# A change to a kernel

A Trainium2 kernel in Tile. Each change is traced through the code before it is run; then its result is given, and at the end why.

## The inputs

From the reference program:

~~~python
D_MODEL = 1024
BATCH = 1
SEQ = 1024
DEPTH = 1
PLE_DIM = 256
D_FF = 2816
SSM_GROUP_CH = 16
SSM_GROUPS = 32
D_SSM = SSM_GROUPS * SSM_GROUP_CH
SSM_STATE = 64
GMLP_HEADS = 8
GMLP_HEAD_DIM = 64
D_GMLP = GMLP_HEADS * GMLP_HEAD_DIM
CHUNK = 128
D_IN = D_SSM + 2 * D_GMLP + 2 * D_MODEL
LN_EPS = 1e-5
DEEPNORM_ALPHA = (2.0 * DEPTH) ** 0.25
DEEPNORM_BETA = (8.0 * DEPTH) ** -0.25
kernel_name = "hybrid_s5_gmlp_macaron_deepnorm"
_first_inputs = setup_inputs
_narrow_inputs = setup_inputs
~~~

The reference program's inputs, by name, type and shape:

~~~text
x: float32 [1, 1024, 1024]
p: float32 [1, 1, 1024, 256]
ffn1_w_in: float32 [1, 1024, 5632]
ffn1_w_out: float32 [1, 2816, 1024]
ln1_g: float32 [1, 1024]
ln1_b: float32 [1, 1024]
mix_w_in: float32 [1, 1024, 3584]
ssm_lambda_re: float32 [1, 32, 64]
ssm_lambda_im: float32 [1, 32, 64]
ssm_log_dt: float32 [1, 32]
ssm_b_re: float32 [1, 32, 64, 16]
ssm_b_im: float32 [1, 32, 64, 16]
ssm_c_re: float32 [1, 32, 16, 64]
ssm_c_im: float32 [1, 32, 16, 64]
ssm_d: float32 [1, 512]
ssm_glu_w: float32 [1, 512, 512]
ssm_glu_b: float32 [1, 512]
gmlp_ln_g: float32 [1, 512]
gmlp_ln_b: float32 [1, 512]
gmlp_w_s: float32 [1, 8, 128, 128]
gmlp_b_s: float32 [1, 8, 128]
up_a: float32 [1, 512, 1024]
up_b: float32 [1, 512, 1024]
mix_w_out: float32 [1, 1024, 1024]
ln2_g: float32 [1, 1024]
ln2_b: float32 [1, 1024]
ffn2_w_in: float32 [1, 1024, 5632]
ffn2_w_out: float32 [1, 2816, 1024]
ln3_g: float32 [1, 1024]
ln3_b: float32 [1, 1024]
ple_w_proj: float32 [1, 256, 1024]
ple_w_gate: float32 [1, 1024, 1024]
~~~

## The kernel

This version passes the check below. Parts that the changes do not touch are left out, as marked.

~~~python
import math
from contextlib import ExitStack
import concourse.bass as bass
import concourse.tile as tile
from concourse import mybir
from concourse.masks import make_identity
from concourse._compat import with_exitstack
F32 = mybir.dt.float32
F32R = mybir.dt.float32r
I32 = mybir.dt.int32
AF = mybir.ActivationFunctionType
ALU = mybir.AluOpType
PSUM = bass.MemoryType.PSUM
DRAM = bass.MemoryType.DRAM
P = 128
T = 1024
D = 1024
NT = T // P
KD = D // P
FF = 2816
NF = FF // P
HT = T // 2
HK = KD // 2
# ... lines 24 to 27 left out
NCK = T // QS
DS = NG * CH
HEADS = 8
HD = 64
CHUNK = 128
EPS = 1e-5
ALPHA = 2.0 ** 0.25
WBUFS = 5
# ... lines 36 to 45 stand in the diff
    nc = tc.nc
    DVE, ACT, POOL, PE = nc.vector, nc.scalar, nc.gpsimd, nc.tensor
    def pool(name, bufs=1, side="left", **kw):
        return tc.tile_pool(name=name, bufs=bufs, side=side, **kw)
    const = ctx.enter_context(pool("const"))
    wraw_p = ctx.enter_context(pool("wraw", RAWBUFS))
    wsp_p = ctx.enter_context(pool("wsp", WBUFS))
    ps = ctx.enter_context(tc.tile_pool(name="ps", bufs=6, space=PSUM))
    pst = ctx.enter_context(tc.tile_pool(name="pst", bufs=2, space=PSUM))
    dram = ctx.enter_context(tc.tile_pool(name="dram", bufs=1, space=DRAM))
    def bank(name):
        return ps.tile([P, 512], F32, name=name, tag="mm")
    def tbank(name):
        return pst.tile([P, 512], F32, name=name, tag="tr")
    def split(hi, lo, src):
        ACT.copy(out=hi, in_=src)
        DVE.tensor_sub(out=lo, in0=src, in1=hi.bitcast(F32))
    pe_us = [0.0]
    put_off = []
    def defer(us, key, fn):
        put_off.append((pe_us[0] + us, key, fn))
# ... lines 67 to 74 left out
    def tick():
        run_due(lambda e: e[0] <= pe_us[0])
    def need_all():
        run_due(lambda e: True)
    def need(*keys):
        run_due(lambda e: e[1] in keys)
    jobs, job_at = [], {}
    made = {}
    def add_job(key, kind, raws):
        job_at[key] = len(jobs)
        jobs.append((key, kind, raws))
    def add_unit(key, pieces):
        add_job(key, "unit", [pieces])
    def cols(w, c0, n):
        return w[:, c0:c0 + n].rearrange("(k p) c -> p k c", p=P)
    w1i, w1o = t["ffn1_w_in"][0], t["ffn1_w_out"][0]
    w2i, w2o = t["ffn2_w_in"][0], t["ffn2_w_out"][0]
# ... lines 92 to 104 stand in the diff
        for si in range(len(sweeps)):
            if si:
                order = order[-WBUFS:] + order[:-WBUFS]
# ... lines 108 to 114 stand in the diff
    for m in range(KD):
        for nm, c0 in (("ga", 3 * DS), ("gb", 3 * DS + D)):
            add_unit((nm, m), [(0, 1024, cols(wm, c0 + m * P, P))])
    for q in range(2):
        add_unit(("gl", q), [(0, 1024, t["ssm_glu_w"][0][q * 256:(q + 1) * 256, :].rearrange("(k p) c -> p k c", p=P))])
# ... lines 120 to 126 stand in the diff
                                      .rearrange("(k p) c -> p k c", p=P))])
        add_unit(("pp", dh), [(0, 1024, wpp[:, dh * 512:(dh + 1) * 512].rearrange("(k p) c -> p k c", p=P))])
    loads = [(ji, pieces) for ji, (_, _, raws) in enumerate(jobs) for pieces in raws]
    first_load, n_loads = [], 0
    for _, _, raws in jobs:
        first_load.append(n_loads)
        n_loads += len(raws)
    loaded, g_loaded = [], {}
    phase = {}
    def load_raws(upto):
        while len(loaded) <= min(upto, len(loads) - 1):
            i = len(loaded)
            ji, pieces = loads[i]
            raw = wraw_p.tile([P, 1024], F32, name=f"wr{i}", tag="raw")
# ... lines 141 to 145 left out
            loaded.append(raw)
    def load_g(ji):
        key, kind, _ = jobs[ji]
        if kind == "out" and ji not in g_loaded and key[0] in phase:
            nm, _, si, f = key
            tts = phase[nm]["sweeps"][si]
            g = phase[nm]["graw"].tile([P, 3 * P], F32, name=f"gr_{nm}_{si}_{f}", tag="graw")
            i = 0
            while i < len(tts):
# ... lines 155 to 157 left out
                nc.sync.dma_start(out=g[:, i * P:(i + n) * P], in_=phase[nm]["g_d"][f][:, tts[i] * P:(tts[i] + n) * P])
# ... lines 159 to 161 left out
    def make_jobs(upto, loading=True):
        while n_made[0] <= min(upto, len(jobs) - 1):
            i = n_made[0]
            key, kind, raws = jobs[i]
            if kind in ("pair", "pre") and kind not in phase or kind == "out" and key[0] not in phase:
                return
            li = first_load[i]
            load_raws(li + len(raws) - 1)
            if kind in ("pair", "pre"):
                bs = pair_tiles(i, phase["pre" if kind == "pre" else "pair"][1])
                if raws:
                    for _ in pair_steps(i, loaded[li], loaded[li + 1], bs):
                        pass
                for b, d in zip(bs, pre_d[key[-1]] if kind == "pre" or not raws else ()):
                    for x in range(2):
                        if kind == "pre":
                            nc.gpsimd.dma_start(out=d[x], in_=b[x].bitcast(F32))
# ... lines 179 to 184 stand in the diff
                w, (o_nm, f) = None, (key[0], key[-1])
                if raws or kind == "out" and order_of(key).index(f) >= WBUFS:
                    w = (wsp_p.tile([P, 1024], F32R, name=f"wh{i}", tag="hi"),
                         wsp_p.tile([P, 1024], F32R, name=f"wl{i}", tag="lo"))
                    on_chip[o_nm, f] = w
                made[key] = on_chip[o_nm, f]
                if raws:
                    split(*w, loaded[li])
# ... lines 193 to 195 left out
                elif w:
                    for x in range(2):
                        nc.sync.dma_start(out=w[x].bitcast(F32), in_=mo_d[f][x])
                if kind == "out":
                    load_g(i)
                    g, ph = g_loaded.pop(i), phase[key[0]]
                    gh = ph["ghl"].tile([P, 3 * P], F32R, name=f"gh{i}", tag="gh")
                    gl = ph["ghl"].tile([P, 3 * P], F32R, name=f"gl{i}", tag="gl")
                    n = len(ph["sweeps"][key[2]]) * P
                    split(gh[:, :n], gl[:, :n], g[:, :n])
                    made[key] += (gh, gl)
            n_made[0] += 1
            upto_l = li + len(raws) - 1 + RAWBUFS
            while loading and len(loaded) <= min(upto_l, len(loads) - 1):
                load_raws(len(loaded))
    order_of = lambda key: out_order[key[0], key[2]]
    pre_d = [[[dram.tile([P, n], F32, name=f"pre{f}_{b}_{x}") for x in range(2)] for b, n in enumerate((1024, 1024, 1024, 512))]
             for f in range(len(PRE_AT))]
    mo_d = [[dram.tile([P, 1024], F32, name=f"mo{f}_{x}") for x in range(2)] for f in range(KD)]
    def pair_tiles(i, sm):
        return [(wsp_p.tile([P, 1024], F32R, name=f"wh{b}{i}", tag="hi"),
                 wsp_p.tile([P, 1024], F32R, name=f"wl{b}{i}", tag="lo")) for b in "ast"] + \
            [(sm.tile([P, 512], F32R, name=f"wh4_{i}", tag="h4"), sm.tile([P, 512], F32R, name=f"wl4_{i}", tag="l4"))]
    def pair_views(bs):
        v = lambda a, o: a[:, o:o + 512].rearrange("p (k c) -> p k c", c=P)
        return {nm: (v(bs[b][0], o), v(bs[b][1], o)) for nm, b, o in
                (("A11", 0, 0), ("A12", 0, 512), ("S1", 1, 0), ("S2", 1, 512), ("S3", 2, 0), ("S4", 2, 512), ("A22", 3, 0))}
    def pair_steps(i, rg, ru, bs):
        sp_ = phase["pair"][0]
        s12 = sp_.tile([P, 1024], F32, name=f"s12_{i}", tag="s")
        s34 = sp_.tile([P, 1024], F32, name=f"s34_{i}", tag="s")
        a11, a12, a21, a22 = rg[:, :512], rg[:, 512:], ru[:, :512], ru[:, 512:]
        s1, s2, s3, s4 = s12[:, :512], s12[:, 512:], s34[:, :512], s34[:, 512:]
        split(*bs[0], rg)
# ... lines 230 to 239 stand in the diff
    def take(key, ahead):
        make_jobs(job_at[key] + ahead)
        return made.pop(key)
    def unit(key, inner):
        hi, lo = take(key, AHEAD)
        v = lambda a: a.rearrange("p (k c) -> p k c", c=inner)
        return v(hi), v(lo)
    ident = const.tile([P, P], F32, name="ident")
    make_identity(nc, ident)
    VEC, n_rows = {}, 2 * CH
    for nm, v in (("lre", t["ssm_lambda_re"][0].rearrange("(t a) p -> t (a p)", a=2)),
                  ("lim", t["ssm_lambda_im"][0].rearrange("(t a) p -> t (a p)", a=2)),
                  *((f"{gb}{i}", t[f"ln{i}_{gb}"][0].rearrange("(k p) -> k p", p=P)) for i in (1, 2, 3) for gb in "gb"),
                  ("bs", t["gmlp_b_s"][0]), ("glu", t["ssm_glu_b"][0].rearrange("(j p) -> j p", p=P))):
        VEC[nm] = (n_rows, v)
        n_rows += v.shape[0]
    vecs = const.tile([P, P], F32, name="vecs")
# ... lines 257 to 264 stand in the diff
        ldt = rows[0:CH, P:P + 2]
        nc.gpsimd.dma_start(out=ldt, in_=t["ssm_log_dt"][0].rearrange("(t a) -> t a", a=2))
        POOL.tensor_copy(out=rows[0:CH, 0:P].rearrange("t (a p) -> t a p", a=2),
                         in_=ldt.unsqueeze(2).to_broadcast([CH, 2, NS]))
        return rows
    def turn_vecs(rows):
        tb = tbank("vecs_t")
        PE.transpose(tb[:, 0:P], rows[:, 0:P], ident)
        ACT.copy(out=vecs, in_=tb[:, 0:P])
    def load_ln(p, g, b, n, nm):
        gt = p.tile([P, n], F32, name=f"lng_{nm}", tag="lng")
        bt = p.tile([P, n], F32, name=f"lnb_{nm}", tag="lnb")
        for i, (w, v) in enumerate(((gt, g), (bt, b))):
            nc.gpsimd.dma_start(out=w, in_=v[0].partition_broadcast(P))
        return gt, bt
    small = ctx.enter_context(pool("small", 3))
    def normalize(y, n, nm):
        nst = n // 512
        st = small.tile([P, 2, 6], F32, name=f"st_{nm}", tag="st")
        for i in range(nst):
            DVE.bn_stats(out=st[:, i, :], in_=y[:, i * 512:(i + 1) * 512])
        mv = small.tile([P, 2], F32, name=f"mv_{nm}", tag="mv")
        DVE.bn_aggr(out=mv, in_=st[:, :nst, :].rearrange("p a b -> p (a b)"))
        r = small.tile([P, 4], F32, name=f"rs_{nm}", tag="rs")
        h, rv, w = r[:, 0:1], r[:, 1:2], r[:, 2:3]
        DVE.tensor_scalar(out=h, in0=mv[:, 1:2], scalar1=EPS, scalar2=0.5, op0=ALU.add, op1=ALU.mult)
        DVE.tensor_scalar(out=rv.bitcast(I32), in0=h.bitcast(I32), scalar1=-0.5,
                          scalar2=float(0x5F3759DF - (1 << 22) - (1 << 31)), op0=ALU.mult, op1=ALU.add)
        for _ in range(3):
            DVE.scalar_tensor_tensor(out=w, in0=rv, scalar=h, in1=rv, op0=ALU.mult, op1=ALU.mult)
            DVE.scalar_tensor_tensor(out=rv, in0=w, scalar=-1.5, in1=rv, op0=ALU.add, op1=ALU.mult)
        DVE.tensor_scalar(out=y, in0=y, scalar1=mv[:, 0:1], scalar2=rv, op0=ALU.subtract, op1=ALU.mult)
    def to_T(src, xh, xl, tt, nm, tmp=None, gbT=None, qs=(0, 1)):
        for q in qs:
            tb = tbank(f"xt_{nm}_{tt}_{q}")
            for i in range(4):
                k = 4 * q + i
                PE.transpose(tb[:, i * P:(i + 1) * P], src[:, k * P:(k + 1) * P], ident)
            if gbT is not None:
                xf = tmp.tile([P, 512], F32, name=f"xf_{nm}_{tt}_{q}", tag="sg")
                for i in range(4):
                    k = 4 * q + i
                    ACT.activation(out=xf[:, i * P:(i + 1) * P], in_=tb[:, i * P:(i + 1) * P], func=AF.Identity,
                                   scale=vec(f"g{gbT}")[:, k:k + 1], bias=vec(f"b{gbT}")[:, k:k + 1])
                tb = xf
            split(xh[:, 4 * q:4 * q + 4, tt * P:(tt + 1) * P], xl[:, 4 * q:4 * q + 4, tt * P:(tt + 1) * P],
                  tb.rearrange("p (k c) -> p k c", c=P))
    halves = {}
    def to_blocks(src, xc, tt, nm, tmp, gbT=None, qs=(0, 1)):
        j, h = tt % 4, tt // 4
        for q in qs:
            tb = tbank(f"xt_{nm}_{tt}_{q}")
            for i in range(4):
                k = 4 * q + i
                PE.transpose(tb[:, i * P:(i + 1) * P], src[:, k * P:(k + 1) * P], ident)
            if q == 0:
                halves[nm, tt] = tmp.tile([P, 1024], F32, name=f"xr_{nm}_{tt}", tag="s")
            xr = halves[nm, tt][:, q * 512:(q + 1) * 512]
            if gbT is None:
# ... lines 324 to 329 left out
            def put(name, x):
                cs = slice(j * P, (j + 1) * P)
                split(xc[name][0][:, :, cs], xc[name][1][:, :, cs], x.rearrange("p (k c) -> p k c", c=P))
            if (h, q) != (1, 0):
                put(("B11", "B21", None, "B22")[2 * h + q], xr)
        if 1 not in qs or h == 0:
            return
        x11, x12, x21, x22 = (halves[nm, j + 4 * h_][:, q_ * 512:(q_ + 1) * 512] for q_ in range(2) for h_ in range(2))
        sub = lambda o, a, b: DVE.tensor_tensor(out=o, in0=a, in1=b, op=ALU.subtract)
        sub(x11, x12, x11)
        put("T1", x11)
        sub(x12, x22, x12)
        sub(x22, x22, x11)
        put("T2", x22)
# ... lines 344 to 361 stand in the diff
            PE.matmul(idle[:, 0:P], lhsT=ident, rhs=ident, start=True, stop=True)
    def mm3(acc, a, b, start, stop):
        (ah, al), (bh, bl) = a, b
        PE.matmul(acc, lhsT=ah, rhs=bh, start=start, stop=False)
        PE.matmul(acc, lhsT=ah, rhs=bl, start=False, stop=False)
        PE.matmul(acc, lhsT=al, rhs=bh, start=False, stop=stop)
        pe_us[0] += 3 * 0.216 * bh.shape[-1] / 512
    def three(acc, terms):
        n = len(terms)
        for i, (a, b) in enumerate(terms):
            tick()
            mm3(acc, a, b, i == 0, i == n - 1)
    def at(w, *ix):
        return w[0][ix], w[1][ix]
    def snake(accs, n, lhs, rhs, done):
        order = list(range(0, n, 2))
        if snaked[0]:
            order.reverse()
        snaked[0] = not snaked[0]
        for q in order:
            for i, acc in enumerate(accs):
                tick()
                for k in (q, q + 1):
                    mm3(acc, lhs(i, k), rhs(k), k == order[0], k == order[-1] + 1)
                if q == order[-1]:
                    done(i, acc)
    snaked = [False]
    def prod(acc, cs, a, b, start, stop):
        for k in range(HK):
            tick()
            (ah, al), (bh, bl) = (x[:, k, :] for x in a), (x[:, k, cs] for x in b)
            for i, (p, q) in enumerate(((ah, bh), (ah, bl), (al, bh))):
                PE.matmul(acc[:, cs], lhsT=p, rhs=q, start=start and k == 0 and i == 0, stop=stop and k == HK - 1 and i == 2,
                          skip_group_check=True)
            pe_us[0] += 3 * 0.233 * bh.shape[-1] / 512
    def hidden(nm, xc, g_d, ep, cut, feed=()):
# ... lines 398 to 400 left out
        for f, cs in [(0, slice(0, cut)), (0, slice(cut, HT))] + [(f, slice(0, HT)) for f in range(1, NF)]:
            if cs.start == 0:
                w, es = take((nm, "h", f), 0), [ep.tile([P, HT], F32, name=f"e{b}_{nm}_{f}", tag=f"e{b}",
                                                        bufs=2 if b < 2 else 1) for b in range(4)]
            b1, b2, b3 = (bank(f"p{b}_{nm}_{f}_{cs.start}") for b in range(3))
            s1, s2, s3, s5 = (e[:, cs] for e in es)
# ... lines 407 to 413 stand in the diff
                prod(acc, cs, w[a], xc[b], start, stop)
            late = bool(feed)
            if not late:
                ahead()
            p(b1, "A11", "B11", True, False)
            ACT.copy(out=s1, in_=b1[:, cs])
            p(b3, "S1", "T1", True, False)
            ACT.copy(out=s5, in_=b3[:, cs])
            p(b1, "S2", "T2", False, False)
# ... lines 423 to 425 left out
            p(b2, "A12", "B21", True, True)
            DVE.tensor_tensor(out=s1, in0=s1, in1=b2[:, cs], op=ALU.add)
            ACT.activation(out=s1, in_=s1, func=AF.Silu)
            p(b1, "S3", "T3", False, False)
            ACT.copy(out=s3, in_=b1[:, cs])
            p(b3, "S4", "B22", False, True)
            DVE.tensor_tensor(out=s2, in0=s2, in1=b3[:, cs], op=ALU.add)
            ACT.activation(out=s2, in_=s2, func=AF.Silu)
            DVE.tensor_tensor(out=s3, in0=s3, in1=s5, op=ALU.add)
            p(b1, "A22", "T4", False, True)
# ... lines 436 to 443 stand in the diff
    def out_phase(nm, n, y_of, after, hook=None):
        sweeps = phase[nm]["sweeps"]
        last = job_at[nm, "o", len(sweeps) - 1, out_order[nm, len(sweeps) - 1][-1]]
        def operands(si, f):
            i = job_at[nm, "o", si, f]
            return take((nm, "o", si, f), min(AHEAD, max(last - i, 0)))
        for si, tts in enumerate(sweeps):
            po = {(tt, dh): bank(f"po_{nm}_{tt}_{dh}") for tt in tts for dh in range(2)}
            order, ops = out_order[nm, si], {}
            tail = 2
            def products(f, i, tt):
                wh, wl, gh, gl = ops[f]
                first, end = f == order[0], f == order[-1]
                c = slice(i * P, (i + 1) * P)
                for dh in range(2):
                    ds_ = slice(dh * 512, (dh + 1) * 512)
                    mm3(po[tt, dh], (gh[:, c], gl[:, c]), (wh[:, ds_], wl[:, ds_]), first, end)
            ys = {}
            for fi, f in enumerate(order[:-tail]):
                ops[f] = operands(si, f)
                for i, tt in enumerate(tts):
                    tick()
                    products(f, i, tt)
                i, r = divmod(fi - (n - tail) // 2, n // 8)
                if r == 0 and 0 <= i < len(tts):
                    ys[tts[i]] = y_of(tts[i])
                if hook is not None:
                    hook(si, fi)
            for f in order[-tail:]:
                ops[f] = operands(si, f)
            if si == len(sweeps) - 1:
                make_jobs(last + 1)
            for i, tt in enumerate(tts):
                for f in order[-tail:]:
                    tick()
                    products(f, i, tt)
                y = ys[tt]
                for dh in range(2):
                    ds_ = slice(dh * 512, (dh + 1) * 512)
# ... lines 483 to 488 stand in the diff
        return phase["pair"][0]
    def blocks_of(p, nm):
# ... lines 491 to 498 stand in the diff
    with pool("xc1", side="right") as xc_p, ExitStack() as hs:
        xc = blocks_of(xc_p, "1")
        xtmp = pair_pools(hs, "f1", 5)
        ep = hs.enter_context(pool("ev1", 2))
        phase["pre"] = None, hs.enter_context(pool("pre"))
        xs = {}
        def load_x(tt):
            xs[tt] = wsp_p.tile([P, D], F32, name=f"xs{tt}", tag="lo" if tt >= 4 else "hi")
            nc.sync.dma_start(out=xs[tt], in_=x_v[tt])
        def x_blocks(j, eng):
            xa, xb = xs.pop(j), xs.pop(j + 4)
            lo, hi = slice(0, 512), slice(512, 1024)
            t13, t24 = (xtmp.tile([P, 1024], F32, name=f"xd{i}_{j}", tag="s") for i in range(2))
            todo = [lambda o=o, p=p, q=q: eng.tensor_tensor(out=o, in0=p, in1=q, op=ALU.subtract) for o, p, q in (
                (t13[:, lo], xb[:, lo], xa[:, lo]),
                (t24[:, lo], xb[:, hi], t13[:, lo]),
                (t13[:, hi], xb[:, hi], xb[:, lo]),
                (t24[:, hi], xa[:, hi], t24[:, lo]))]
            return {"B11": xa[:, lo], "B21": xa[:, hi], "B22": xb[:, hi], "T1": t13[:, lo], "T2": t24[:, lo],
                    "T3": t13[:, hi], "T4": t24[:, hi]}, todo
        def x_T(j, name):
            tb, src = tbank(f"xt_x0_{j}_{name}"), blocks[j][name]
            for i in range(4):
                PE.transpose(tb[:, i * P:(i + 1) * P], src[:, i * P:(i + 1) * P], ident)
            cs = slice(j * P, (j + 1) * P)
            split(xc[name][0][:, :, cs], xc[name][1][:, :, cs], tb.rearrange("p (k c) -> p k c", c=P))
        by_text = ExitStack()
        by_text.enter_context(tc.manual_schedule(engines={nc.sync.engine, nc.scalar.engine, nc.vector.engine}))
        blocks = {}
        use = ("B11", "T1", "T2", "B21", "T3", "B22", "T4")
        for tt in (0, 4):
            load_x(tt)
# ... lines 531 to 537 stand in the diff
        blocks[0], todo = x_blocks(0, DVE)
        for fn in todo:
            fn()
        blocks[1], todo = x_blocks(1, DVE)
        w0 = pair_tiles(0, phase["pair"][1])
        made["f1", "h", 0] = pair_views(w0)
        n_made[0] = 1
        steps = pair_steps(0, loaded[0], loaded[1], w0)
        load_raws(2)
        for tt in (2, 6):
            load_x(tt)
        for i, name in enumerate(use):
            x_T(0, name)
            keep_busy(3)
            if 2 <= i < 6:
                todo[i - 2]()
        next(steps)
        for tt in (3, 7):
# ... lines 556 to 562 stand in the diff
                blocks[j], todo = x_blocks(j, POOL)
                for fn in todo:
                    fn()
        def second(i):
# ... lines 567 to 573 stand in the diff
    xt_p = xt_stack.enter_context(pool("xt1", side="right"))
    xh = xt_p.tile([P, KD, T], F32R, name="xh")
# ... lines 576 to 585 stand in the diff
    def after1(tt, y):
        def keep():
# ... lines 588 to 608 stand in the diff
                  lambda k: at(us[k // 2], slice(None), k % 2), lambda i, acc: evac(4 * half + i, acc))
    with ExitStack() as mx:
        nat = lambda a, k, tt: a[:, k, tt * P:(tt + 1) * P]
        strided = lambda a, k, s: a[:, k, :].rearrange("p (c s) -> p s c", s=QS)[:, s, :]
        v = z1.tile([P, NT, 512], F32, name="v", tag="z")
        last = {}
        def ev_v(tt, pz):
            ACT.activation(out=v[:, tt, :], in_=pz, func=AF.Gelu_apprx_tanh)
            normalize(v[:, tt, :], 512, f"v_{tt}")
            last["v"] = DVE.tensor_tensor(out=v[:, tt, :], in0=v[:, tt, :], in1=gbv[0], op=ALU.mult)
# ... lines 619 to 625 stand in the diff
        mp = mx.enter_context(pool("mp"))
        sigp = mx.enter_context(pool("sigp", 2))
        wst = mp.tile([P, HEADS, CHUNK], F32, name="wst")
        bst = vec("bs")
        wsn = wraw_p.tile([P, 1024], F32, name="wsn", tag="raw").rearrange("p (h s) -> p h s", s=CHUNK)
# ... lines 631 to 633 left out
        def ws_T(q):
            tb = tbank(f"ws_{q}")
            for i in range(4):
                PE.transpose(tb[:, i * P:(i + 1) * P], wsn[:, 4 * q + i, :], ident)
            ACT.copy(out=wst[:, 4 * q:4 * q + 4, :], in_=tb.rearrange("p (h s) -> p h s", s=CHUNK))
        for q in range(2):
            defer(50.0, ("ws", q), lambda q=q: ws_T(q))
        za = z2.tile([P, NG, QS, CH], F32, name="za", tag="za")
        def ev_a(s, pz):
            last["a"] = ACT.copy(out=za[:, :, QS - 1 - s, :], in_=pz.rearrange("p (g i) -> p g i", i=CH))
        z_block("za", strided, ev_a)
        xg = z2.tile([P, NG, NCK], F32, name="xg", tag="zb")
        def xg_T(q):
            tb = tbank(f"xg_{q}")
            for i in range(4):
                PE.transpose(tb[:, i * P:(i + 1) * P], za[:, 4 * q + i, :, :].rearrange("p s i -> p (s i)"), ident)
            (ACT.copy if q % 2 else DVE.tensor_copy)(out=xg[:, 4 * q:4 * q + 4, :], in_=tb.rearrange("p (g c) -> p g c", c=NCK))
        for q in range(NG // 4):
            defer(3.0 + 1.3 * q, ("xg", q), lambda q=q: xg_T(q))
        u = z2.tile([P, NT, 512], F32, name="u", tag="za")
        z_block("zu", nat, lambda tt, pz: ACT.activation(out=u[:, tt, :], in_=pz, func=AF.Gelu_apprx_tanh))
        need(("ws", 0), ("ws", 1))
        for h in range(HEADS):
            pb = bank(f"pb_{h}")
            pbv = pb.rearrange("p (c d) -> p c d", d=HD)
            uh = u[:, :, h * HD:(h + 1) * HD]
            PE.matmul(pbv, lhsT=wst[:, h, :], rhs=v[:, :, h * HD:(h + 1) * HD], start=True, stop=True)
            DVE.scalar_tensor_tensor(out=uh, in0=pbv, scalar=bst[:, h:h + 1], in1=uh, op0=ALU.add, op1=ALU.mult)
        y = z1.tile([P, QS, DS], F32, name="y", tag="z")
        def gate(m, gi, h):
            nm = ("ga", "gb")[gi]
# ... lines 665 to 685 left out
        for i in range(4 * KD):
            if i % 3 == 0 and i // 3 <= n_slices:
                with ExitStack() as st:
                    for ins in last.values() if i == 0 else ():
                        st.enter_context(tc.issue_after(ins.ins))
                    more = next(slices, None) is not None
# ... lines 692 to 717 left out
        for h in range(2):
            hs = slice(h * 512, (h + 1) * 512)
            for j in range(4):
                pg = bank(f"pglu_{h}_{j}")
                js = slice(j * P, (j + 1) * P)
                three(pg, [((wgl[k // 2][0][:, k % 2, js], wgl[k // 2][1][:, k % 2, js]),
                            (yg["h"][:, k, hs], yg["l"][:, k, hs])) for k in range(4)])
                sg = glp.tile([P, 512], F32, name=f"glu_{h}_{j}", tag=f"glu{j % 2}")
# ... lines 726 to 728 left out
    ya_p = ab_stack.enter_context(pool("ya", side="right"))
    yah = ya_p.tile([P, 4, T], F32R, name="yah")
    yal = ya_p.tile([P, 4, T], F32R, name="yal")
    for h in range(2):
        hs = slice(h * 512, (h + 1) * 512)
# ... lines 734 to 737 left out
    yp = f2_stack.enter_context(pool("y2", 3))
    sp_ = pair_pools(f2_stack, "f2")
    out_pools(out_stack, "mo", PSWEEPS, mix_d, side="left")
    with pool("t2", 2) as tmp:
        need(*[("yb", j) for j in range(8)])
        for m in range(KD):
            w = unit(("up", m), P)
            hh = [slice(h * 512, (h + 1) * 512) for h in range(2)]
            sg = [[tmp.tile([P, 512], F32, name=f"s{nm}_{m}_{h}", tag=tg) for nm, tg in (("ga", "sg"), ("gb", "gf"))]
                  for h in range(2)]
            acc = [[bank(f"p{nm}_{m}_{h}") for nm in ("ua", "ub")] for h in range(2)]
# ... lines 749 to 751 left out
            for gi, (yh, yl) in ((1, (ybh, ybl)), (0, (yah, yal))):
                for h, hs in enumerate(hh):
                    three(acc[h][gi], [(at(w, slice(None), 4 * gi + k), (yh[:, k, hs], yl[:, k, hs])) for k in range(4)])
            for h, hs in enumerate(hh):
                for gi in (1, 0):
                    DVE.tensor_tensor(out=sg[h][gi], in0=sg[h][gi], in1=acc[h][gi], op=ALU.mult)
                DVE.tensor_tensor(out=sg[h][0], in0=sg[h][0], in1=sg[h][1], op=ALU.add)
                nc.gpsimd.dma_start(out=mix_d[m][:, hs], in_=sg[h][0])
    ab_stack.close()
# ... lines 761 to 768 stand in the diff
    hidden("f2", xc, g2_d, ep, 384)
    f2_stack.close()
    xc_stack.close()
    xa = ctx.enter_context(pool("xa3")).tile([P, NT, D], F32, name="xa3")
    xt_p = ctx.enter_context(pool("xt3", side="right"))
    xh = xt_p.tile([P, KD, T], F32R, name="xh3")
# ... lines 775 to 781 stand in the diff
        nc.gpsimd.dma_start(out=y, in_=x2_d[tt])
        DVE.tensor_tensor(out=y, in0=y, in1=gb2[0], op=ALU.mult)
        DVE.tensor_tensor(out=y, in0=y, in1=gb2[1], op=ALU.add)
        return y
    def after3(tt, y):
# ... lines 787 to 794 stand in the diff
        nc.sync.dma_start(out=pr, in_=t["p"][0, 0].rearrange("(n p) d -> p n d", p=P))
        pth = pp_.tile([P, 2, T], F32R, name="pth")
        ptl = pp_.tile([P, 2, T], F32R, name="ptl")
        def p_T(q, k):
            tb = tbank(f"pt_{k}_{q}")
            for i in range(4):
                PE.transpose(tb[:, i * P:(i + 1) * P], pr[:, 4 * q + i, k * P:(k + 1) * P], ident)
            split(pth[:, k, q * 512:(q + 1) * 512], ptl[:, k, q * 512:(q + 1) * 512], tb)
        for q in range(2):
            for k in range(2):
                defer(13.0 + 20.0 * q + 1.5 * k, ("p", q), lambda q=q, k=k: p_T(q, k))
        for dh in range(2):
            ds_ = slice(dh * 512, (dh + 1) * 512)
            us = [unit(("pg", dh, q), 512) for q in range(4)]
            wp = unit(("pp", dh), 512)
            cut = lambda a, tt, k: a[:, k, tt * P:(tt + 1) * P]
            gates = {}
            def embed(t0):
                need(("p", t0 // 4))
                for tt in (t0, t0 + 1):
                    acc, sg = bank(f"ppp_{dh}_{tt}"), gates.pop(tt)
                    three(acc, [((cut(pth, tt, k), cut(ptl, tt, k)), at(wp, slice(None), k)) for k in range(2)])
                    DVE.tensor_tensor(out=sg, in0=sg, in1=acc, op=ALU.mult)
                    DVE.tensor_tensor(out=sg, in0=sg, in1=xa[:, tt, ds_], op=ALU.add)
                    nc.scalar.dma_start(out=out[0, tt * P:(tt + 1) * P, ds_], in_=sg)
            for t0 in range(0, NT, 2):
                def gated(i, acc):
                    sg = plt_p.tile([P, 512], F32, name=f"ple_{dh}_{t0 + i}", tag="sg")
                    ACT.activation(out=sg, in_=acc, func=AF.Sigmoid)
                    gates[t0 + i] = sg
                need(("x", t0), ("x", t0 + 1))
                snake([bank(f"ppg_{dh}_{t0 + i}") for i in range(2)], KD,
                      lambda i, k: (cut(xh, t0 + i, k), cut(xl, t0 + i, k)), lambda k: at(us[k // 2], slice(None), k % 2), gated)
                if t0:
                    embed(t0 - 2)
            embed(NT - 2)
def ssm_params(nc, const, pool, t, ident, tbank, par, early, manual):
    DVE, ACT, POOL, PE = nc.vector, nc.scalar, nc.gpsimd, nc.tensor
    NP_ = NG // 2
    def keep(nm, shape):
        par[nm] = const.tile(shape, F32, name=f"par_{nm}")
        return par[nm]
    with pool("sprm") as sp:
# ... lines 838 to 842 left out
        def tt(op, a, b, o=None):
# ... lines 844 to 858 left out
        add = lambda a, b, o=None: tt(ALU.add, a, b, o)
# ... lines 860 to 914 left out
        tsc(c_, 1.0, ALU.add, o=c_)
# ... lines 916 to 938 left out
        while n < QS:
            shp = [P, NP_, n]
            x1, x2 = big[:, 0, :, 0:n], big[:, 1, :, 0:n]
# ... lines 942 to 983 left out
        DVE.reciprocal(out=den, in_=den)
# ... lines 985 to 1013 left out
def ssm_slices(nc, sp, bank, tbank, par, ident, xg, y, defer, need):
    DVE, ACT, POOL, PE = nc.vector, nc.scalar, nc.gpsimd, nc.tensor
    SL = 2
# ... lines 1017 to 1024 left out
    for sl in range(NG // SG):
        t0 = sl * SL
        tsl = slice(t0, t0 + SL)
        def tmp(nm, n=SL * P):
            return sp.tile([P, n], F32, name=f"ssm_{nm}_{sl}", tag=nm)
        def cmul(eng, or_, oi, ar, ai, br, bi, x1, x2, conj=False):
# ... lines 1031 to 1078 left out
        DVE.tensor_tensor(out=kt[0:CH, :], in0=kt[0:CH, :],
                          in1=dm[:, sl * SG:(sl + 1) * SG, :].rearrange("p g i -> p (g i)"), op=ALU.add)
# ... lines 1081 to 1083 left out
        x1, x2 = tmp("x1"), tmp("x2")
# ... lines 1085 to 1096 left out
        def states(sl=sl, t0=t0, tmp=tmp, e=e, er=er, ei=ei, x1=x1, x2=x2):
# ... lines 1098 to 1118 left out
            y1, y2 = v3(x1)[:, :, c1], v3(x2)[:, :, c1]
# ... lines 1120 to 1161 left out
~~~

## The check

Each version is built for the chip and then run in the instruction-level simulator with its race detector on. The run must end, and the outputs must be finite and agree with the reference within bounds. A version can fail by a data race, a semaphore race, a deadlock, NaN or inf, wrong values, a read of memory that it has not written, or a refusal by the build. The simulator fills memory that was never written with NaN and refuses most reads of bytes that still belong to an earlier tile. Tile gives a tile its slot at its first write; tiles of one tag take their slots in the order in which the code first writes them, while other ready work may be reordered; a deadlock over slots is found when the kernel is built.

## Change 1, to the kernel above

~~~diff
--- before.py
+++ after.py
@@ -36,10 +36,14 @@
 RAWBUFS = 3
 AHEAD = 3
 XC = ("B21", "B22", "T4", "T3", "B11", "T1", "T2")
-SWEEPS = ((0, 1, 2), (3, 4, 5), (6, 7))
 PSWEEPS = ((0, 4, 1), (5, 2, 6), (3, 7))
-PRE_AT = (9, 15)
-LN_US = 13.0
+OUT = (("S1", "T1", False, 1, 1, True, False), ("S4", "B22", True, 0, 1, True, False),
+       ("A12", "B21", False, 0, 0, True, False), ("A11", "B11", False, 0, 0, False, False),
+       ("S2", "T2", True, 0, 1, False, True), ("S3", "T3", True, 1, 1, False, False), ("A22", "T4", True, 1, 0, True, True))
+GX = ("A11", "A12", "A22", "S1", "S2", "S3", "S4")
+NP = NF // 2
+PRE_AT = (8, 14)
+LN2_US = 13.0, 10.0, 8.5
 MAGIC = 12582912.0
 @with_exitstack
 def hybrid_layer(ctx, tc, t, out):
@@ -92,13 +96,22 @@
     wm, wmo = t["mix_w_in"][0], t["mix_w_out"][0]
     upa, upb = t["up_a"][0], t["up_b"][0]
     wpg, wpp = t["ple_w_gate"][0], t["ple_w_proj"][0]
-    def ffn_jobs(nm, w_in, w_out, sweeps):
+    def ffn_jobs(nm, w_in, w_out, g_d):
+        rows = lambda f: w_out[f * P:(f + 1) * P, :]
         for f in range(NF):
             pair = lambda w, f: [[(0, 1024, cols(w, f * P, P))], [(0, 1024, cols(w, FF + f * P, P))]]
             if nm == "f1" and f in PRE_AT:
                 add_job(("pre", PRE_AT.index(f)), "pre", pair(w2i, PRE_AT.index(f)))
+            if f % 2:
+                add_job((nm, "ws", f // 2), "wsum", [[(0, 1024, rows(f - 1))], [(0, 1024, rows(f))]])
             add_job((nm, "h", f), "pair", [] if nm == "f2" and f < len(PRE_AT) else pair(w_in, f))
-        out_jobs(nm, w_out, NF, sweeps)
+        for p, (a, b, *_) in enumerate(OUT):
+            for i in range(NP):
+                y, x = {"T1": (0, 0), "T3": (0, 1), "T4": (1, 0), "T2": (1, 1)}.get(b, (int(b[1]) - 1, int(b[2:] or 0) - 1))
+                w = wt_d[nm][i][y] if b[0] == "T" else rows(2 * i + y)
+                add_unit((nm, "s", p, i), [(0, 512, w[:, x * 512:(x + 1) * 512]), (512, 512, g_d[i][a])])
+    g1_d, g2_d = ([{x: dram.tile([P, HT], F32, name=f"g_{nm}_{i}_{x}") for x in GX} for i in range(NP)] for nm in ("f1", "f2"))
+    wt_d = {nm: [[dram.tile([P, D], F32, name=f"wt_{nm}_{i}_{y}") for y in range(2)] for i in range(NP)] for nm in ("f1", "f2")}
     out_order = {}
     def out_jobs(nm, w_out, n, sweeps):
         order = list(range(n))
@@ -108,7 +121,7 @@
             out_order[nm, si] = order
             for i, f in enumerate(order):
                 add_job((nm, "o", si, f), "out", [] if si and (i < WBUFS or nm == "mo") else [[(0, 1024, w_out[f * P:(f + 1) * P, :])]])
-    ffn_jobs("f1", w1i, w1o, SWEEPS)
+    ffn_jobs("f1", w1i, w1o, g1_d)
     for nm, c0 in (("zv", 2 * DS), ("za", 0), ("zu", DS)):
         for q in range(4):
             add_unit((nm, q), [(0, 1024, wm[q * 256:(q + 1) * 256, c0:c0 + 512].rearrange("(k p) c -> p k c", p=P))])
@@ -120,7 +133,7 @@
     for m in range(KD):
         add_unit(("up", m), [(0, 512, cols(upa, m * P, P)), (512, 512, cols(upb, m * P, P))])
     out_jobs("mo", wmo, KD, PSWEEPS)
-    ffn_jobs("f2", w2i, w2o, SWEEPS)
+    ffn_jobs("f2", w2i, w2o, g2_d)
     for dh in range(2):
         for q in range(4):
             add_unit(("pg", dh, q), [(0, 1024, wpg[q * 256:(q + 1) * 256, dh * 512:(dh + 1) * 512]
@@ -179,6 +192,12 @@
                         else:
                             nc.sync.dma_start(out=b[x].bitcast(F32), in_=d[x])
                 made[key] = pair_views(bs)
+            elif kind == "wsum":
+                (b11, b12), (b21, b22) = ((r[:, :512], r[:, 512:]) for r in loaded[li:li + 2])
+                for o, x, y in ((b11, b12, b11), (b12, b22, b12), (b22, b22, b11), (b21, b21, b22)):
+                    DVE.tensor_tensor(out=o, in0=x, in1=y, op=ALU.subtract)
+                for y in range(2):
+                    nc.gpsimd.dma_start(out=wt_d[key[0]][key[2]][y], in_=loaded[li + y])
             else:
                 for j in range(i, min(i + RAWBUFS, len(jobs))):
                     load_g(j)
@@ -230,10 +249,12 @@
         yield
         DVE.tensor_tensor(out=s1, in0=a21, in1=a22, op=ALU.add)
         DVE.tensor_tensor(out=s2, in0=s1, in1=a11, op=ALU.subtract)
+        yield
         split(*bs[1], s12)
         yield
         DVE.tensor_tensor(out=s3, in0=a11, in1=a21, op=ALU.subtract)
         DVE.tensor_tensor(out=s4, in0=a12, in1=s2, op=ALU.subtract)
+        yield
         split(*bs[2], s34)
         yield
         split(*bs[3], a22)
@@ -257,8 +278,8 @@
     def vec(nm):
         o, v = VEC[nm]
         return vecs[:, o:o + v.shape[0]]
-    def load_vecs():
-        rows = const.tile([P, P + 2], F32, name="rows")
+    def load_vecs(p):
+        rows = p.tile([P, HT], F32, name="rows", tag="e4", bufs=1)
         POOL.memset(rows[:, 0:P], 0.0)
         for o, v in VEC.values():
             nc.gpsimd.dma_start(out=rows[o:o + v.shape[0], 0:P], in_=v)
@@ -344,18 +365,22 @@
         put("T3", x12)
         sub(x21, x21, x22)
         put("T4", x21)
-    def norm_tile(y, tt, nm, transposed, keep, wait=0.0, ln_us=LN_US):
-        def first():
-            normalize(y, D, f"{nm}_{tt}")
-            defer(ln_us + wait / 2, ("x", tt), lambda: transposed((0,)))
+    def norm_tile(y, tt, nm, transposed, keep, t0, t1, wait=0.0):
         def rest():
             transposed((1,))
             keep()
         if wait:
-            defer(wait, ("x", tt), first)
+            defer(wait, ("n", tt), lambda: normalize(y, D, f"{nm}_{tt}"))
         else:
-            first()
-        defer(wait * 1.5 + ln_us + 1.9 + (4.0 if wait else 0.0), ("x", tt), rest)
+            normalize(y, D, f"{nm}_{tt}")
+        defer(t0, ("x", tt), lambda: transposed((0,)))
+        defer(t1, ("x", tt), rest)
+    def norm_half(y, tt, *a):
+        h, j = divmod(tt, 4)
+        if h:
+            norm_tile(y, tt, *a, 9.0 + 6.5 * j, 11.5 + 6.5 * j)
+        else:
+            norm_tile(y, tt, *a, 17.0 + 11.0 * j, 21.0 + 11.0 * j, 3.0 + 11.0 * j)
     def keep_busy(n):
         idle = bank("idle")
         for _ in range(n):
@@ -407,7 +432,7 @@
             need(*[("x", 4 * h + j) for j in range(cs.start // P, cs.stop // P) for h in range(2)])
             def ahead():
                 if cs.stop == HT:
-                    make_jobs(job_at[nm, "h", f + 1] if f + 1 < NF else job_at[nm, "h", f] + 1)
+                    make_jobs(job_at[nm, "h", f + 1] if f + 1 < NF else job_at[nm, "h", f] + 2)
             def p(acc, a, b, start, stop):
                 if feed:
                     feed.pop(0)()
@@ -436,8 +461,21 @@
             DVE.scalar_tensor_tensor(out=s1, in0=s1, scalar=0.5, in1=b1[:, cs], op0=ALU.mult, op1=ALU.mult)
             DVE.scalar_tensor_tensor(out=s2, in0=s2, scalar=0.5, in1=s3, op0=ALU.mult, op1=ALU.mult)
             if cs.stop == HT:
-                for h in range(2):
-                    nc.gpsimd.dma_start(out=g_d[f][:, h * HT:(h + 1) * HT], in_=es[h])
+                def put(x, g):
+                    nc.gpsimd.dma_start(out=g_d[f // 2][x], in_=g)
+                def total(x, o, a, b, op):
+                    DVE.tensor_tensor(out=o, in0=a, in1=b, op=op)
+                    put(x, o)
+                put("A12" if f % 2 else "A11", es[0])
+                if f % 2 == 0:
+                    a11, a21 = es[:2]
+                else:
+                    put("A22", es[1])
+                    ss = [ep.tile([P, HT], F32, name=f"g{b}_{nm}_{f}", tag=f"e{b}", bufs=1) for b in (2, 3, 4)]
+                    total("S1", ss[0], a21, es[1], ALU.add)
+                    total("S2", ss[1], ss[0], a11, ALU.subtract)
+                    total("S3", a21, a11, a21, ALU.subtract)
+                    total("S4", ss[2], es[0], ss[1], ALU.subtract)
     def out_pools(es, nm, sweeps, g_d, bufs=3, side="right"):
         phase[nm] = dict(sweeps=sweeps, g_d=g_d, graw=es.enter_context(pool(f"graw_{nm}", 3, side=side)),
                          ghl=es.enter_context(pool(f"ghl_{nm}", bufs, side=side)))
@@ -483,6 +521,37 @@
                     DVE.scalar_tensor_tensor(out=y[:, ds_], in0=y[:, ds_], scalar=ALPHA, in1=po[tt, dh],
                                              op0=ALU.mult, op1=ALU.add)
                 after(tt, y)
+    def out_strassen(nm, y_of, after, hook=None):
+        last = job_at[nm, "s", len(OUT) - 1, NP - 1]
+        ys, count = {}, 0
+        for p, (_, _, more, h, dh, fresh, end) in enumerate(OUT):
+            if not more:
+                acc = [bank(f"po_{nm}_{p}_{t}") for t in range(4)]
+            for g in ((0, 1),) + tuple((i,) for i in range(2, NP - 2)) + ((NP - 2, NP - 1),):
+                ops = [take((nm, "s", p, i), max(min(AHEAD, last - job_at[nm, "s", p, i]), 0)) for i in g]
+                for t in range(4):
+                    tick()
+                    for i, (hi, lo) in zip(g, ops):
+                        c = slice(512 + t * P, 512 + (t + 1) * P)
+                        for k, (a, b) in enumerate(((hi, hi), (hi, lo), (lo, hi))):
+                            PE.matmul(acc[t], lhsT=a[:, c], rhs=b[:, :512], start=not more and i == 0 and k == 0,
+                                      stop=i == NP - 1 and k == 2, skip_group_check=True)
+                        pe_us[0] += 3 * 0.233
+                    if g[-1] == NP - 1:
+                        tt, ds_ = 4 * h + t, slice(dh * 512, (dh + 1) * 512)
+                        y = ys[tt][:, ds_]
+                        if fresh:
+                            DVE.scalar_tensor_tensor(out=y, in0=y, scalar=ALPHA, in1=acc[t], op0=ALU.mult, op1=ALU.add)
+                        else:
+                            DVE.tensor_tensor(out=y, in0=y, in1=acc[t], op=ALU.add)
+                        if end:
+                            after(tt, ys[tt])
+                count += len(g)
+                if count % 2 and len(ys) < NT and count > 2:
+                    tt = (len(ys) + 4) % NT
+                    ys[tt] = y_of(tt)
+                if hook is not None:
+                    hook(count)
     def pair_pools(es, nm, bufs=3):
         phase["pair"] = es.enter_context(pool(f"sp_{nm}", bufs)), es.enter_context(pool(f"sm_{nm}", 1))
         es.callback(phase.pop, "pair")
@@ -491,8 +560,7 @@
         return {x: [p.tile([P, HK, HT], F32R, name=f"{x}{hl}_{nm}") for hl in "hl"] for x in XC}
     par = {}
     x_v = t["x"][0].rearrange("(n p) d -> n p d", p=P)
-    g1_d, g2_d, mix_d = ([dram.tile([P, T], F32, name=f"{nm}_{f}") for f in range(n)]
-                         for nm, n in (("g1_d", NF), ("g2_d", NF), ("mix_d", KD)))
+    mix_d = [dram.tile([P, T], F32, name=f"mix_d_{f}") for f in range(KD)]
     x1_d = dram.tile([NT, P, D], F32, name="x1_d")
     x2_d = dram.tile([NT, P, D], F32, name="x2_d")
     y_stack, out_stack = ExitStack(), ExitStack()
@@ -531,7 +599,7 @@
         load_raws(1)
         for tt in (1, 5):
             load_x(tt)
-        rows = load_vecs()
+        rows = load_vecs(ep)
         warm = const.tile([P, 1], F32, name="warm")
         ACT.activation(out=warm, in_=ident[:, 0:1], func=AF.Silu)
         keep_busy(14)
@@ -556,7 +624,7 @@
             load_x(tt)
         def first(i):
             x_T(1, use[i])
-            if i in (1, 3, 5):
+            if i != 4:
                 next(steps, None)
             if i in (4, 6):
                 j = i // 2
@@ -567,7 +635,7 @@
             by_text.close()
             for j in (2, 3):
                 x_T(j, use[i])
-        defer(60.0, ("vecs",), lambda: turn_vecs(rows))
+        defer(25.0, ("vecs",), lambda: turn_vecs(rows))
         hidden("f1", xc, g1_d, ep, 256, [lambda i=i, fn=fn: fn(i) for fn in (first, second) for i in range(7)])
     xt_stack = ExitStack()
     par_p = xt_stack.enter_context(pool("par", side="right"))
@@ -576,10 +644,7 @@
     xl = xt_p.tile([P, KD, T], F32R, name="xl")
     def store(x_d):
         return lambda tt: lambda y: nc.gpsimd.dma_start(out=x_d[tt], in_=y)
-    def norms(nm, gb, transposed, keep):
-        return lambda tt, y: norm_tile(y, tt, nm, gb, transposed, keep(tt))
-    out_pools(out_stack, "f1", SWEEPS, g1_d, 5)
-    yp = y_stack.enter_context(pool("y1", 3, side="right"))
+    yp = y_stack.enter_context(pool("y1", NT, side="right"))
     tmp = y_stack.enter_context(pool("t1", 2, side="right"))
     gb = load_ln(y_stack.enter_context(pool("ln1", side="right")), t["ln1_g"], t["ln1_b"], D, "1")
     prm = ssm_params(nc, par_p, pool, t, ident, tbank, par, (vec("lre"), vec("lim"), vecs[:, 0:CH]), lambda: tc.manual_schedule(engines={POOL.engine}))
@@ -588,21 +653,27 @@
             POOL.tensor_tensor(out=y, in0=y, in1=gb[0], op=ALU.mult)
             POOL.tensor_tensor(out=y, in0=y, in1=gb[1], op=ALU.add)
             nc.gpsimd.dma_start(out=x1_d[tt], in_=y)
-        norm_tile(y, tt, "x1", lambda qs: to_T(y, xh, xl, tt, "x1", tmp, 1, qs), keep, 6.0 * (tt % 3 + 1) if tt < 6 else 0)
+        norm_half(y, tt, "x1", lambda qs: to_T(y, xh, xl, tt, "x1", tmp, 1, qs), keep)
     def y_load(p, nm, src):
         def load(tt):
             y = p.tile([P, D], F32, name=f"y_{nm}_{tt}", tag="y")
             nc.gpsimd.dma_start(out=y, in_=src(tt))
             return y
         return load
-    out_phase("f1", NF, y_load(yp, "1", lambda tt: x_v[tt]), after1,
-              lambda si, f: next(prm, None) if f >= 2 else None)
+    out_strassen("f1", y_load(yp, "1", lambda tt: x_v[tt]), after1, lambda n: next(prm, None) if n % 2 == 0 else None)
     sig_d = dram.tile([KD, 2, P, 2, 512], F32, name="sig_d")
     slots_stack = ExitStack()
     z1 = slots_stack.enter_context(pool("z1"))
-    def z_block(nm, lhs, evac):
+    def z_block(nm, lhs, evac, by_tile=False):
         us = [unit((nm, q), 512) for q in range(4)]
         for half in range(2):
+            if half and by_tile:
+                for tt in range(4, 8):
+                    need(("x", tt))
+                    acc = bank(f"p{nm}_{tt}")
+                    snake([acc], KD, lambda i, k: (lhs(xh, k, tt), lhs(xl, k, tt)), lambda k: at(us[k // 2], slice(None), k % 2),
+                          lambda i, acc: evac(tt, acc))
+                break
             need(*[("x", 4 * half + i) for i in range(4)])
             accs = [bank(f"p{nm}_{4 * half + i}") for i in range(4)]
             snake(accs, KD, lambda i, k: (lhs(xh, k, 4 * half + i), lhs(xl, k, 4 * half + i)),
@@ -619,7 +690,7 @@
             last["p"] = POOL.tensor_tensor(out=v[:, tt, :], in0=v[:, tt, :], in1=gbv[1], op=ALU.add)
         with pool("lnv", side="right") as lnp:
             gbv = load_ln(lnp, t["gmlp_ln_g"], t["gmlp_ln_b"], 512, "v")
-            z_block("zv", nat, ev_v)
+            z_block("zv", nat, ev_v, True)
         y_stack.close()
         out_stack.close()
         z2 = slots_stack.enter_context(pool("z2"))
@@ -761,8 +832,9 @@
     xc_stack = ExitStack()
     xc = blocks_of(xc_stack.enter_context(pool("xc2", side="right")), "2")
     def after2(tt, y):
+        us = LN2_US[[tt in ts for ts in PSWEEPS].index(True)]
         norm_tile(y, tt, "x2", lambda qs: to_blocks(y, xc, tt, "x2", sp_, 2, qs),
-                  lambda: nc.gpsimd.dma_start(out=x2_d[tt], in_=y), ln_us=10.0 if tt in PSWEEPS[1] else LN_US)
+                  lambda: nc.gpsimd.dma_start(out=x2_d[tt], in_=y), us, us + 1.9)
     out_phase("mo", KD, y_load(yp, "2", lambda tt: x1_d[tt]), after2)
     out_stack.close()
     ep = f2_stack.enter_context(pool("ev2", 2))
@@ -775,7 +847,6 @@
     xl = xt_p.tile([P, KD, T], F32R, name="xl3")
     tmp = ctx.enter_context(pool("t3", 2, side="right"))
     gb3 = load_ln(ctx.enter_context(pool("ln3", side="right")), t["ln3_g"], t["ln3_b"], D, "3")
-    out_pools(out_stack, "f2", SWEEPS, g2_d, 5)
     gb2 = load_ln(out_stack.enter_context(pool("ln2", side="right")), t["ln2_g"], t["ln2_b"], D, "2")
     def x2(tt):
         y = xa[:, tt, :]
@@ -787,8 +858,8 @@
         def keep():
             POOL.tensor_tensor(out=y, in0=y, in1=gb3[0], op=ALU.mult)
             POOL.tensor_tensor(out=y, in0=y, in1=gb3[1], op=ALU.add)
-        norm_tile(y, tt, "x3", lambda qs: to_T(y, xh, xl, tt, "x3", tmp, 3, qs), keep, 6.0 * (tt % 3 + 1) if tt < 6 else 0)
-    out_phase("f2", NF, x2, after3)
+        norm_half(y, tt, "x3", lambda qs: to_T(y, xh, xl, tt, "x3", tmp, 3, qs), keep)
+    out_strassen("f2", x2, after3)
     out_stack.close()
     with pool("pl") as pp_, pool("plt", 5) as plt_p:
         pr = pp_.tile([P, NT, 256], F32, name="pr")
~~~

### Trace

1. Hunks in order, without judgement.
- Constants: `SWEEPS` and `LN_US` go; `OUT`, `GX`, `NP`=11 and `LN2_US` come; `PRE_AT` becomes (8, 14).
- `ffn_jobs`: adds `wsum` jobs, 7×11 "s" units, and DRAM tiles `g_*` and `wt_*`.
- `make_jobs`: a `wsum` branch on the "raw" tiles.
- `pair_steps`: two more yields. `load_vecs`: `rows` moves to tag "e4" of the ev pool.
- `norm_tile`/`norm_half`: new delays and a key `("n", tt)`.
- `hidden`: last look-ahead +2; writes A and S blocks; tags e2 to e4.
- `out_strassen`: four "mm" banks, all `ys` live.
- Prelude, `y1` with 8 buffers, `z_block` by tile, `after2` timing, removed out pools.

2. Algebra of the weight sums. `b11=b12-b11` is T1, `b12=b22-b12` is T3, `b22=b22-T1` is T2, `b21=b21-T2` is minus T4. Stored row 0 holds [T1, T3] and row 1 holds [-T4, T2]. The map gives T1 (0,0), T3 (0,1), T4 (1,0), T2 (1,1), which agrees. "B21" gives y=1, x=0. For "T1" the eager default computes `int(b[2:] or 0)` = 0, so no exception.

3. Algebra of the g sums. Even f gives a11 (token half 0) and a21 (half 1); odd f gives A12 and A22. S1=a21+A22, S2=S1-a11, S3=a11-a21 in place, S4=A12-S2. S1 reads a21 before S3 overwrites it, in text order.

4. `OUT` by hand. p0 adds S1·T1 to C22. p1 keeps the banks and adds S1T1+S4B22 to C12. p2 adds A12B21 to C11. p3 starts fresh and adds A11B11 to C11. p4 adds A11B11+S2T2 to C12, closing half 0. p5 adds that sum plus S3T3 to C22, now complete. p6 adds it minus A22·T4 to C21, closing half 1. ALPHA is applied once per quadrant (`fresh` on p0, p1, p2, p6). All four quadrants match Winograd's form.

5. PSUM across p. Does a matmul with `start=False` after a `stop` still add? The Trainium skill's PSUM page says last_mm has no observable effect and that among matmuls only a first_mm clears bits; each acc owns its bank, so it adds. The DVE read between is ordered by tile dependencies. Fresh accs at p2 use two free banks, then wait for DVE reads already emitted.

6. Are `ys` present in time? Counts run 2,3,…,9,11. Odd counts 3,5,7,9 load tt 4,5,6,7 before the p0 end at group (9,10). Count 11 loads 0; 13, 15, 17 load 1, 2, 3; p1 ends at 22. `y1` has 8 slots for 8 tiles.

7. wsp slots (5). `take(0)` makes 0..3 and `take(1)` makes 4: five live. Middle: `take(2)` makes 5, reusing slot 0, whose matmuls are emitted. At (9,10), jobs 9..13 are live, five again. At f=21 of `hidden` the pair holds 3 and two units make 5. The final take has ahead 0.

8. Is g or wt read before it is written? Making `h 21` (at f=20) prefetches three raws: units 0..2, reading `g_d[0..2]["S1"]`, written at f=1, 3, 5, and `wt_d[0..2][0]`, written long before. At f=21 the prefetch reaches unit 4, written at f=9. Units 5 and later are loaded only from `out_strassen`. Making `ws 10` prefetches unit 0 after `wt_d` 0. All writes precede in text.

9. Raw slots (3). A `wsum` raw is released by its DMA out, emitted before the next load that needs it. Lines 141 to 145, which place a piece, are left out; a 2-D piece was already used by the out jobs, and 512-wide pieces by "up".

10. ev tags. e0/e1 have two buffers: a11/a21 from even f and the odd pair coexist; the next even f needs the slot after S2, S3 and the DMA. `ss` on e2 and e3 follow the last uses of `es[2]`, `es[3]`. `rows` on e4: must be read before `ss[2]` is written at f=1. PE time is about 19.6 per f, so `turn_vecs` at 25 is emitted in f=1, ahead of `total("S4")` near 39. That explains 60 becoming 25.

11. `pair_steps` now has six segments. Calls: one in the prelude, then i=0 (s1, s2), 1 (split S1/S2), 2 (s3, s4), 3 (split S3/S4), 5 (split A22). The feed is popped once before the loop, and `p` pops it before `prod`: S1 is read after i=2, S3 after i=5, A22 after i=6. Each write comes first.

12. Norm keys. Could `need(("x", …))` run a transpose before its `("n", …)`? Half 0 is handed over at the p4 end; p5 and p6 add about 61 us of ticks, while the latest n is at 36 and the latest rest at 54. All run by tick. Half 1 normalizes at once. `need(("x", tt))` per tile covers both x entries. `gb` is freed only after `zv`. `after2` indexes a sweep and keeps the order 0,4,1,5,…; `to_blocks` still sees j before j+4.

13. Space. Hidden f1 in bytes: xc 114688, raw 12288, wsp 40960, s 20480, sm 4096, ev 14336, pre 4096: 210944. Adding ident, vecs and warm about 1056 and small about 384 gives 212384 against about 212,800. Hidden f2, with y2 12288, s 12288 and no pre, gives the same. The f1 out phase: y1 +20480, out pools -19968, rows about -544: slightly smaller. It fits, tightly; constants in left-out lines could matter.

14. Hook count. The old code gave 18×3=54 calls to `prm`; the new code gives 4 or 5 per p, 31 in all. The yields of `ssm_params` are left out, so whether 31 exhaust it cannot be settled; this is an open risk.

15. `z_block` by tile: each tt takes its bank, `snake` opens at `order[0]` and closes at `order[-1]+1` in both directions, and `nat` slices tt. `LN_US` and `SWEEPS` have no printed use left.

16. Weighing. No fault is found. The riskiest new access is the prefetch of `g_d[i][a]` in "s" units, closed by `put` at f=1, 3, 5 coming before the f=20 look-ahead. What remains is the thin space margin and the 31 calls. The forecast is a pass.

Verdict before the run: it passes the check (chance of passing: 80 in 100).

### Result

The version passed the check. It also gave the right result on a Trainium2 chip.

## Why change 1 passed

A near version deadlocked:

~~~text
DeadlockException: Deadlock detected!
Tile wh4_5_1083 (needed by I-1097, InstTensorCopy from kernel.py::65) is waiting for a slot of tag 'h4' of pool 'sm_f1' (bufs=1); all of that tag's slots are held by wh4_3_932.
Tile g4_f1_1_1051 (needed by I-1058, InstTensorTensor from kernel.py::467) is waiting for a slot of tag 'e4' of pool 'ev1' (bufs=1); all of that tag's slots are held by rows_366.
Tile e3_f1_2_1063 (needed by I-1128, InstTensorCopy from kernel.py::446) is waiting for a slot of tag 'e3' of pool 'ev1' (bufs=1); all of that tag's slots are held by g3_f1_1_1050.
[cut]
~~~

From that version to this one:

~~~diff
--- before.py
+++ after.py
@@ -636,5 +636,5 @@
             for j in (2, 3):
                 x_T(j, use[i])
-        defer(60.0, ("vecs",), lambda: turn_vecs(rows))
+        defer(25.0, ("vecs",), lambda: turn_vecs(rows))
         hidden("f1", xc, g1_d, ep, 256, [lambda i=i, fn=fn: fn(i) for fn in (first, second) for i in range(7)])
     xt_stack = ExitStack()
~~~

The place that broke in the near version is tag `e4` of pool `ev1`, which has one slot. `load_vecs` now takes it for `rows` (`tag="e4", bufs=1`). At f=1 `hidden` needs the same slot for `ss[2]`, which `total("S4", ...)` first writes. By the given rule, tiles of one tag are first written in code order, so the last read of `rows`, the transpose in `turn_vecs`, must be able to run before that write.

Each `prod` over 512 columns adds 4 × 3 × 0.233, about 2.8, to `pe_us`. Seven make about 19.6 per f. `defer(25.0, ("vecs",), ...)` therefore fires inside f=1 (19.6 to 39.1), ahead of the S4 total at its end.

At 60.0, the only line that differs, it fires early in f=3. The message shows the ring: `g4_f1_1` waits for `rows`. `g3_f1_1`, which the S4 total reads, cannot be freed, so `e3_f1_2` waits. `wh4_3`, the pair of f=2, then stays held, and `wh4_5`, the pair of f=3, waits for it. The message is cut before it reaches the transpose. That the transpose stands behind these on the PE is likely, from the code's order.

The trace in hindsight. The forecast was right. Step 10 decided it: it names the shared `e4` slot, puts `turn_vecs` at 25 in f=1 before `total("S4")` near 39, and reads the move from 60 as the reason. The recount agrees: 19.6 per f, f=1 ending at 39.1. Step 14 rested on left-out lines of `ssm_params`; its 31 calls recount as 4, 5, 4, 5, 4, 5, 4, and the pass settles that doubt for this version. The pass also shows that the kernel fits; step 13's count of 212384 of about 212,800 bytes, about 400 to spare, covers only the printed tiles, so the exact margin stays open. Step 9 left lines 141 to 145 open, and the pass covers them too. The correct result on the chip is separate evidence from the simulator's pass.

To carry over. When a tile is moved into a one-slot tag that a loop also writes, compute where its deferred last read is emitted and check that this comes before the loop's first write of that tag.
